# A change to a kernel

A Trainium2 kernel in Tile. Each change is traced through the code before it is run; then its result is given, and at the end why.

## The inputs

From the reference program:

~~~python
D_MODEL = 2048
BATCH = 1
SEQ = 256
DEPTH = 1
CHUNK = 64
N_MIXERS = 2
EPS = 1e-6
GLA_HEADS = 4
GLA_KEY_WIDTH = D_MODEL // 2
GLA_VAL_WIDTH = D_MODEL
GLA_DK = GLA_KEY_WIDTH // GLA_HEADS
GLA_DV = GLA_VAL_WIDTH // GLA_HEADS
GLA_GATE_RANK = 16
GLA_GATE_TEMP = 16.0
GLA_IN_WIDTH = 2 * GLA_KEY_WIDTH + 2 * GLA_VAL_WIDTH + GLA_GATE_RANK
S5_WIDTH = D_MODEL // 2
S5_GROUP = 16
S5_GROUPS = S5_WIDTH // S5_GROUP
S5_STATE = 64
S5_DT_MIN = 1e-3
S5_DT_MAX = 1e-1
S5_EIG_CLIP = -1e-4
MLP_HIDDEN = 4 * D_MODEL
kernel_name = "hybrid_gla_s5_stream_block"
~~~

The reference program's inputs, by name, type and shape:

~~~text
x: float32 [1, 256, 2048]
gla_norm: float32 [1, 2048]
gla_w_in: float32 [1, 2048, 6160]
gla_w_gate_up: float32 [1, 16, 1024]
gla_b_gate: float32 [1, 1024]
gla_o_norm: float32 [1, 512]
gla_w_out: float32 [1, 2048, 2048]
s5_norm: float32 [0, 2048]
s5_w_in: float32 [0, 2048, 1024]
s5_lam_re: float32 [0, 64, 64]
s5_lam_im: float32 [0, 64, 64]
s5_log_dt: float32 [0, 64]
s5_b_re: float32 [0, 64, 64, 16]
s5_b_im: float32 [0, 64, 64, 16]
s5_c_re: float32 [0, 64, 16, 64]
s5_c_im: float32 [0, 64, 16, 64]
s5_d: float32 [0, 1024]
s5_w_out: float32 [0, 1024, 4096]
mlp_norm: float32 [1, 2048]
mlp_w_up: float32 [1, 2048, 8192]
mlp_w_down: float32 [1, 8192, 2048]
final_norm: float32 [2048]
~~~

## The kernel

This version passes the check below. Parts that the changes do not touch are left out, as marked.

~~~python
from collections import deque
from contextlib import ExitStack, contextmanager
import concourse.bass as bass
import concourse.tile as tile
from concourse import mybir
from concourse._compat import with_exitstack
from concourse.masks import make_identity
F32 = mybir.dt.float32
F32R = mybir.dt.float32r
AF = mybir.ActivationFunctionType
ALU = mybir.AluOpType
P = 128
T = 256
NT = T // P
X_FORMED = (0, 1, 4)
D = 2048
KT = D // P
HEADS = 4
DK = 256
DV = 512
KEYW = HEADS * DK
RANK = 16
CHUNK = 64
GATE_TEMP = 16.0
HID = 8192
EPS = 1e-6
G = 1024
GT = 512
WMAX = G + RANK
SLOT = 1088
WRAP = 16
ROW = 320
CUT = 12
OFF = 48
EVEN = (5, 6)
MR = 2 * GT
ROUNDS = HID // MR
WARM = 8
FINE = 3
@with_exitstack
def tile_gla_mlp(ctx, tc, x, xt, cols, w_vg, w_in, w_gate, w_out, w_up, w_down, final_norm, out):
    nc = tc.nc
    const = ctx.enter_context(tc.tile_pool(name="const", bufs=1))
    big = ctx.enter_context(tc.tile_pool(name="big", bufs=2))
    mid = ctx.enter_context(tc.tile_pool(name="mid", bufs=1))
    shared = ctx.enter_context(tc.tile_pool(name="shared", bufs=1))
    wpool = ctx.enter_context(tc.tile_pool(name="wpool", bufs=5))
    tmp = ctx.enter_context(tc.tile_pool(name="tmp", bufs=2))
    st = ctx.enter_context(tc.tile_pool(name="st", bufs=3))
    psum = ctx.enter_context(tc.tile_pool(name="psum", bufs=1, space=bass.MemoryType.PSUM))
    dram = ctx.enter_context(tc.tile_pool(name="dram", bufs=1, space=bass.MemoryType.DRAM))
    acc_free, aux_free = deque(range(6)), deque([6, 7])
    def psum_bank(i, name="acc"):
        return psum.tile([P, 512], F32, tag=f"b{i}", name=name)
    def acc_banks(n):
        acc_free.rotate(-n)
        return [psum_bank(acc_free[k - n]) for k in range(n)]
    def aux_bank():
        aux_free.rotate(-1)
        return psum_bank(aux_free[-1], "aux")
    side, jobs = deque(), deque()
    def pump(n=1):
        with tc.issue_after(last_hi[0].ins), tc.issue_after(last_lo[0].ins):
            for _ in range(n):
                if side:
                    side.popleft()()
            if jobs:
                jobs.popleft()()
    def flush():
        while side:
            side.popleft()()
    last_mm, newest, ordered = [None], [None], [False]
    last_load, last_hi, last_lo, last_sum, last_end = [None], [None], [None], [None], [None]
    def copy_hi(to, raw):
        with ExitStack() as order:
            if last_end[0]:
                order.enter_context(tc.issue_after(last_end[0]))
            if ordered[0]:
                order.enter_context(tc.issue_after(last_hi[0].ins))
            last_hi[0] = nc.scalar.copy(to, raw)
    def slots():
        return [wpool.tile([P, SLOT], F32R, tag=i, name=i) for i in ("hi", "lo")]
    def parts(raw, n, to, pieces=None):
        hi, lo = to
        for s in (slice(*p) for p in pieces or [(0, n)]):
            copy_hi(hi[:, s], raw[:, s])
            with ExitStack() as order:
                if last_sum[0]:
                    order.enter_context(tc.issue_after(last_sum[0]))
                last_lo[0] = nc.vector.tensor_tensor(lo[:, s], raw[:, s], hi[:, s].bitcast(F32), op=ALU.subtract)
        return hi, lo
    n_raw = [None]
    def raw_tile():
        if n_raw[0] is not None:
            n_raw[0] += 1
            if n_raw[0] % 7 == 0:
                return wpool.tile([P, G], F32, tag="more", name="raw", bufs=1)
        return wpool.tile([P, WMAX], F32, tag="raw", name="raw", bufs=6)
    def weights(src, n, pieces=None, room=None, gap=None):
        to = room or slots()
        raw = raw_tile()
        loads, pieces = pieces or ([(0, n)], [(0, n)])
        for s in (slice(*p) for p in loads):
            dst = raw[:, s]
            if len(src.shape) == 3:
                dst = dst.rearrange("p (i c) -> p i c", i=2)
                with ExitStack() as order:
                    if n_raw[0] == 7:
                        order.enter_context(tc.issue_after(last_load[0].ins))
                    last_load[0] = nc.sync.dma_start(out=dst, in_=src)
                between = SLOT - OFF - 2 * GT if gap else 0
                to = [a[:, OFF - between : OFF + 2 * GT + between].rearrange("p (i c) -> p i c", i=2)[:, :, between:] for a in to]
                copy_hi(to[0], dst)
                with ExitStack() as order:
                    if last_sum[0]:
                        order.enter_context(tc.issue_after(last_sum[0]))
                    last_lo[0] = nc.vector.tensor_tensor(to[1], dst, to[0].bitcast(F32), op=ALU.subtract)
                return to
            else:
                last_load[0] = (nc.sync if last_load[0] else nc.scalar).dma_start(out=dst, in_=src[:, s])
        return parts(raw, n, to, pieces)
    def halves(o, x, w, first, last):
        n = w.shape[-1]
        for c in range(0, n, T) if n % T == 0 else (0,):
            m = slice(c, c + T) if n % T == 0 else slice(0, n)
            newest[0] = nc.tensor.matmul(o[:, m], x, w[:, m], start=first and c == 0, stop=last, skip_group_check=True).ins
    def natural(row, source, n, cuts, pumps=1, ahead=None, order=range(KT)):
        acc = acc_banks(NT * len(cuts))
        acc = [acc[t * len(cuts) : (t + 1) * len(cuts)] for t in range(NT)]
        for step, kt in enumerate(order):
            wh, wl = weights(source(kt), n, ahead and ahead(kt))
            terms = lambda t: [(row(kt, t)[x], (wh, wl)[y]) for x, y in ((0, 0), (0, 1), (1, 0))]
            if ahead and step == 0:
                for c, (lo, hi) in enumerate(cuts):
                    for i in (0, 2, 1):
                        for t in range(NT):
                            s, w = terms(t)[i]
                            halves(acc[t][c], s, w[:, lo:hi], i == 0, False)
            else:
                odd = [c for c, (lo, hi) in enumerate(cuts) if (hi - lo) % T]
                for group in ([c for c in range(len(cuts)) if c not in odd], odd):
                    for t in range(NT):
                        for i, (s, w) in enumerate(terms(t)):
                            for c in group:
                                lo, hi = cuts[c]
                                halves(acc[t][c], s, w[:, lo:hi], step == 0 and i == 0, step == KT - 1 and i == 2)
            if step < KT - 1:
                pump(pumps)
        return acc
    def pair_of(w, kp, c0, even):
        return weights(w[2 * kp * P : 2 * (kp + 1) * P, c0 : c0 + GT].rearrange("(i p) c -> p i c", p=P), 2 * GT, gap=kp in even)
    def turned(row, w, c0, even=(0,), acc=None):
        acc = acc or acc_banks(GT // P // 2)
        for kp in range(KT // 2):
            wh, wl = pair_of(w, kp, c0, even)
            for i in range(2):
                kt = 2 * kp + i
                ah, al = row(kt)
                for j in range(GT // P):
                    s = slice(j * P, (j + 1) * P)
                    o = acc[j // 2][:, j % 2 * T : (j % 2 + 1) * T]
                    for n, (u, m) in enumerate(((wh, ah), (wh, al), (wl, ah))):
                        nc.tensor.matmul(
                            o, u[:, i, s], m, start=kt == 0 and n == 0 and j % 2 == 0,
                            stop=kt == KT - 1 and n == 2, skip_group_check=True,
                        )
                if kt < KT - 1:
                    pump()
        return acc
    def weight_sums(u):
        nc.vector.tensor_tensor(u[:, 2], u[:, 0], u[:, 2], op=ALU.subtract)
        return nc.vector.tensor_tensor(u[:, 1::2], u[:, 1::2], u[:, 2:3].to_broadcast([P, 2, T]), op=ALU.subtract)
    MADE_OUT = ((1, 1), (2, 1), (3, 1), (3, 6))
    MADE_DOWN = ()
    MADE_AT = ((2,), (4,), (2,), (10,))
    made = {}
    def make_sums(key, src):
        made[key] = dram.tile([2, P, G], F32, tag=f"made{len(made)}", name="made")
        raw, to = [], []
        def high():
            raw.append(raw_tile()[:, :G])
            with tc.issue_after(last_load[0].ins):
                last_load[0] = nc.sync.dma_start(out=raw[0].rearrange("p (i c) -> p i c", i=2), in_=src)
            u = raw[0].rearrange("p (f s) -> p f s", f=4)
            nc.vector.tensor_tensor(u[:, 0], u[:, 0], u[:, 1], op=ALU.add)
            weight_sums(u)
            to.extend(slots())
            nc.scalar.copy(to[0][:, :G], raw[0])
            nc.gpsimd.dma_start(out=made[key][0], in_=to[0][:, :G].bitcast(F32))
        def low():
            nc.vector.tensor_tensor(to[1][:, :G], raw[0], to[0][:, :G].bitcast(F32), op=ALU.subtract)
            nc.gpsimd.dma_start(out=made[key][1], in_=to[1][:, :G].bitcast(F32))
        return high, low
    def make_all():
        pair = lambda w, c0, g: w[c0 : c0 + 2 * P, g * GT : (g + 1) * GT].rearrange("(i p) c -> p i c", p=P)
        todo = [make_sums((None, g, kp), pair(w_out, 2 * kp * P, g)) for g, kp in MADE_OUT]
        todo += [make_sums((ROUNDS - 1, g, kp), pair(w_down, (ROUNDS - 1) * MR + 2 * kp * P, g)) for g, kp in MADE_DOWN]
        for places in MADE_AT:
            now = [lambda: None] * (KT - 1)
            for at in places:
                now[at], now[at + 1] = todo.pop(0)
            yield now
    S3, S2, S1, S4, A12, A11, A22, A21 = range(8)
    def form_sums(f, tt):
        tt(f[:, S3], f[:, A21], f[:, A11], ALU.subtract)
        tt(f[:, S2 : S1 + 1], f[:, A22 : A22 + 1].to_broadcast([P, 2, P]), f[:, 0::7], ALU.add)
        tt(f[:, S4], f[:, A12], f[:, S2], ALU.subtract)
# ... lines 208 to 210 left out
    def then_mm():
        with ExitStack() as order:
            if last_mm[0]:
                order.enter_context(tc.issue_after(last_mm[0]))
            yield
        last_mm[0] = newest[0]
    made_o = []
    def group(src_of, banks, sum_ids, order, summed, between, row, at_of, combine, put, filled=True, ready_of=lambda kp: None, rows_of={}):
# ... lines 219 to 223 left out
        def product(bank, o, a, w, n, last=False):
            for x in a[: 2 - n]:
                for d in range(0, w.shape[-1], T):
                    newest[0] = nc.tensor.matmul(
                        bank[:, o + d : o + d + T], x, w[:, d : d + T],
                        start=(not filled or bank in sums_banks) and bank.name not in begun, stop=last, skip_group_check=True,
                    ).ins
                    begun.add(bank.name)
        def products(these, w, last=False):
            with then_mm():
                for n in range(2):
                    for bank, o, a, c in these:
                        product(bank, o, a, w[n][:, c], n, last and n == 1)
        for step, kp in enumerate(order):
# ... lines 238 to 241 left out
            if ready is not None:
                if not made_o:
                    made_o.extend(big.tile([P, 4 * G + 64], F32R, tag="C", name="pre")[:, : 4 * G].rearrange("p (b i c) -> b p i c", b=2, i=2))
# ... lines 245 to 255 left out
            else:
                last_load[0] = nc.sync.dma_start(out=raw.rearrange("p (i c) -> p i c", i=2), in_=src)
            w = parts(raw, 2 * GT, slots(), [(T * by, 2 * GT)])
            if by:
                if not sums_banks:
                    sums_banks.extend(psum_bank(i) for i in sum_ids)
                at = at_of(kp)
                p16, p57 = sums_banks
# ... lines 264 to 277 left out
            if by:
                def pending(u=raw, at=at, final=kp == [k for k in order if k in summed][-1], to=ready):
                    if not to:
                        to = slots()
                        for a in range(2):
                            copy_hi(*(x.rearrange("p (f s) -> p f s", f=4)[:, a::2] for x in (to[0][:, :G], u)))
# ... lines 284 to 292 left out
    HALF = [(0, 512), (512, 1024)]
    def even_at(a, b):
        order = [kt for kt in range(KT) if kt not in EVEN]
        order.insert(a, EVEN[0])
        order.insert(b, EVEN[1])
        return order
    def rows(w, c0, n=G, r0=0):
        return lambda kt: w[r0 + kt * P : r0 + (kt + 1) * P, c0 : c0 + n]
    colt = const.tile([P, 44], F32, name="colt")
# ... lines 302 to 306 left out
    ones = const.tile([P, P], F32, name="ones")
# ... lines 308 to 311 left out
    one = const.tile([P, 1], F32, name="one")
    nc.scalar.copy(one, ones[:, :1])
    ident = const.tile([P, P], F32, name="ident")
    make_identity(nc, ident)
    mhalf = const.tile([P, 33], F32, name="mhalf")[:, :1]
    nc.gpsimd.memset(mhalf, -0.5)
    zz = big.tile([P, 2, 8, T], F32, tag="C", name="zz")
    kab = big.tile([P, 2, 8, T], F32, tag="C", name="kab")
    xs = [
        [
            big.tile([P, n * ROW + 64], F32R, tag=k + i, name="x" + k, bufs=1)[:, OFF : OFF + n * ROW].rearrange("p (k t) -> p k t", t=ROW)
# ... lines 323 to 326 left out
    def x_row(kt, lo, hi):
        return [a[:, kt - CUT * (kt >= CUT), lo:hi] for a in xs[kt >= CUT]]
    stream_x = lambda kt: x_row(kt, WRAP, WRAP + T)
    xe_gt = mid.tile([P, 4 * T], F32R, tag="ee", name="xe_gt")
    xe = xe_gt[:, : 2 * T].rearrange("p (i k s) -> p i k s", i=2, k=2)
    def plain_x(kt, t):
        return x_row(kt, t * P, (t + 1) * P)
    def row_x(kt, t):
        if kt in EVEN and t == 0:
            return [xe[:, i, EVEN.index(kt)] for i in range(2)]
        return plain_x(kt, t)
    def wrap_input(part, lo, hi):
        h, l = (a[:, lo:hi] for a in xs[part])
        nc.scalar.copy(h[:, :, T : T + WRAP], h[:, :, :WRAP].bitcast(F32))
        nc.vector.tensor_copy(l[:, :, T : T + WRAP], l[:, :, :WRAP].bitcast(F32))
    def from_bank(dst, bank):
        b = bank.rearrange("p (i t) -> p i t", i=2)
        nc.scalar.copy(dst[:, :, WRAP:T], b[:, :, : T - WRAP])
        nc.vector.tensor_copy(dst[:, :, :WRAP], b[:, :, T - WRAP :])
# ... lines 346 to 351 left out
        if kt in x_loads:
# ... lines 353 to 366 left out
    def split_input(kt):
        if kt == KT - 1:
            wrap_input(0, 0, CUT)
        h, l = x_row(kt, 0, T)
        nc.scalar.activation(h, xr[:, kt, :], AF.Copy, scale=g1(kt))
        nc.vector.scalar_tensor_tensor(l, xr[:, kt, :], g1(kt), h.bitcast(F32), op0=ALU.mult, op1=ALU.subtract)
        if kt in EVEN:
            i = EVEN.index(kt)
            nc.scalar.copy(xe[:, 0, i], h[:, :P].bitcast(F32))
            nc.vector.tensor_copy(xe[:, 1, i], l[:, :P].bitcast(F32))
    shared.tile([P, OFF], F32, tag="shift", name="shift")
    x_forms = {kp: shared.tile([P, G], F32R, tag=f"h{i}", name="xf").rearrange("p (i f s) -> p i f s", i=2, f=4) for i, kp in enumerate(X_FORMED)}
    class Halves(dict):
        def __getitem__(self, at):
            p, t, c = at
            i = c.start // G
            return self.get((t, i))[p, c.start - i * G : c.stop - i * G]
    h = Halves()
    GR = 64 + RANK
    wgu = mid.tile([GR, KEYW], F32, tag="db", name="wgu")
    wgs = mid.tile([GR, KEYW + 64], F32R, tag="qt", name="wgs")[:, OFF : OFF + KEYW]
    r1 = const.tile([P, NT], F32, name="r1")
    r1k = const.tile([P, NT], F32, name="r1k")
    def clear_gate():
        nc.gpsimd.memset(wgu, 0.0)
        nc.gpsimd.memset(gn, 0.0)
    def load_x(t, half):
        c = slice(half * G, (half + 1) * G)
        with tc.issue_after(last_load[0].ins):
            nc.sync.dma_start(out=k_rows[:, t, c], in_=x[t * P : (t + 1) * P, c])
    def load_h(t, half):
        h[t, half] = shared.tile([P, G], F32, tag=f"h{2 * half + t}", name="h")
        with tc.issue_after(last_load[0].ins):
            nc.sync.dma_start(out=h.get((t, half)), in_=x[t * P : (t + 1) * P, half * G : (half + 1) * G])
    def load_gate():
        for p in (0, 32, 64):
            with tc.issue_after(last_load[0].ins):
                nc.sync.dma_start(out=wgu[p : p + RANK, :], in_=w_gate)
    k_rows = kab.rearrange("p t b c -> p t (b c)")
    ms1 = st.tile([P, NT], F32, name="ms1", bufs=1)
    def rsqrt(dst, ms):
        nc.gpsimd.tensor_tensor(dst, ms, mhalf, op=ALU.pow)
    def token_ssq(t):
        nc.scalar.activation(k_rows[:, t], k_rows[:, t], AF.Square, accum_out=ms1[:, t : t + 1])
    def token_rsqrt():
        nc.vector.tensor_scalar(ms1, ms1, 1.0 / D, EPS, op0=ALU.mult, op1=ALU.add)
        for t in range(NT):
            rsqrt(r1[:, t : t + 1], ms1[:, t : t + 1])
        nc.vector.tensor_scalar(r1k, r1, DK ** -0.5, None, op0=ALU.mult)
    def split_gate():
        nc.scalar.copy(wgs, wgu)
        nc.vector.tensor_tensor(wgs[64:GR, :], wgu[64:GR, :], wgs[64:GR, :].bitcast(F32), op=ALU.subtract)
    nothing = lambda: None
    def make_x(kp):
        f = in_forms(wpool.tile([P, G], F32, tag="more", name="form", bufs=1))
        for i in range(2):
            kt = 2 * kp + i
            nc.scalar.activation(f[:, A12 + 1 - i :: 2], xr[:, kt, :].rearrange("p (t s) -> p t s", t=NT), AF.Copy, scale=g1(kt))
        form_sums(f, lambda o, x, y, op: nc.vector.tensor_tensor(o, x, y, op=op))
        sh, sl = (x_forms[kp][:, i] for i in range(2))
        nc.scalar.copy(sh, f[:, :A12])
        nc.vector.tensor_tensor(sl, f[:, :A12], sh.bitcast(F32), op=ALU.subtract)
    x_jobs = [nothing] * 5 + [lambda kp=kp: make_x(kp) for kp in X_FORMED[:2]] + [nothing]
    side.extend([clear_gate] + x_jobs + [load_gate, lambda: (load_x(0, 0), make_x(X_FORMED[2])), lambda: load_x(0, 1)])
    side.extend([lambda: (load_x(1, 0), load_x(1, 1), split_gate())])
    side.extend([lambda: token_ssq(0), lambda: (token_ssq(1), token_rsqrt())])
    vh = big.tile([P, NT, D], F32R, tag="B", name="vh")
    vl = big.tile([P, NT, D], F32R, tag="B", name="vl")
    gn = tmp.tile([P, NT, GR], F32, tag="t512", name="gn", bufs=1)
    def put_v(bank, n, t, c0):
        nc.scalar.activation(vh[:, t, c0 : c0 + n], bank[:, :n], AF.Copy, scale=r1[:, t : t + 1])
        nc.vector.scalar_tensor_tensor(
            vl[:, t, c0 : c0 + n], bank[:, :n], r1[:, t : t + 1],
            vh[:, t, c0 : c0 + n].bitcast(F32), op0=ALU.mult, op1=ALU.subtract,
        )
    acc = natural(plain_x, rows(w_vg, 0, WMAX), WMAX, cuts, ahead=input_tile)
    flush()
    wrap_input(1, 0, KT - CUT)
    for t in range(NT):
        put_v(acc[t][0], 512, t, 0)
# ... lines 447 to 452 left out
    dq = const.tile([P, 8, 2], F32, name="dq")
# ... lines 454 to 457 left out
    def turn_gate():
        b = acc_banks(1)[0]
        for t in range(NT):
            nc.tensor.transpose(b[:GR, t * P : (t + 1) * P], gn[:, t, :], ident)
        nc.scalar.copy(gt, b[:GR, :T])
        m = slice(32, 32 + RANK)
        nc.vector.tensor_tensor(gt[m, :], b[m, :T], gt[m, :].bitcast(F32), op=ALU.subtract)
    def gate_logits(i):
        b = acc_banks(1)[0]
        for j in range(2):
            c = 2 * i + j
            nc.tensor.matmul(b[:, j * T : (j + 1) * T], wgs[:, c * P : (c + 1) * P], gt, start=True, stop=True)
        for j in range(2):
            c = 2 * i + j
            o = slice(c * T, (c + 1) * T)
            s = b[:, j * T : (j + 1) * T]
            nc.scalar.activation(z0[:, o], s, AF.Abs, bias=bg(c))
            nc.vector.tensor_scalar(z1[:, o], s, bg(c), 0.0, op0=ALU.add, op1=ALU.min)
    def part(i):
        return slice(i * KEYW, (i + 1) * KEYW), slice(4 * i, 4 * i + 4)
    def gate_exp():
        nc.scalar.activation(z0, z0, AF.Exp, scale=-1.0)
    def gate_ln():
        nc.scalar.activation(z0, z0, AF.Ln, bias=1.0)
    def gate_log(i):
        o, _ = part(i)
        nc.vector.tensor_tensor(z1[:, o], z1[:, o], z0[:, o], op=ALU.subtract)
    def gate_scan(c):
        for lo, hi, before in ((0, P, 0.0), (T - CHUNK, T, 0.0), (P, T - CHUNK, zz[:, 0, c, T - 1 :])):
            nc.vector.tensor_tensor_scan(
                zz[:, 0, c, lo:hi], ones[:, : hi - lo], zz[:, 1, c, lo:hi], before, op0=ALU.mult, op1=ALU.add
            )
    def gate_spans(i):
        _, c = part(i)
        end = z0c[:, c, 1:3, CHUNK - 1 :].to_broadcast([P, 4, 2, P])
        nc.vector.tensor_tensor(z1v[:, c], end, z0v[:, c], op=ALU.subtract)
    def gate_spans_even():
        nonlocal db
        db = mid.tile([P, 8, 2, CHUNK], F32, tag="db", name="db")
        end = z0c[:, :, 0::3, CHUNK - 1 :].to_broadcast([P, 8, 2, CHUNK])
        nc.vector.tensor_tensor(db, end, z0c[:, :, 0::3, :], op=ALU.subtract)
    def gate_decays():
        nc.scalar.activation(z1, z1, AF.Exp, scale=1.0 / GATE_TEMP)
    def gate_decays_even():
        nc.scalar.activation(db, db, AF.Exp, scale=1.0 / GATE_TEMP)
        nc.scalar.activation(dq, z0v[:, :, 1, CHUNK - 1 :: CHUNK], AF.Exp, scale=1.0 / GATE_TEMP)
# ... lines 504 to 510 left out
    for g in gate:
        side.extend([g, nothing])
    def decay_k(c):
        kc = kab[:, 0, c].rearrange("p (b s) -> p b s", b=4)
        kb = kab[:, 1, c, :P].rearrange("p (b s) -> p b s", b=2)
        nc.vector.tensor_tensor(kb, kc[:, 0::3], db[:, c], op=ALU.mult)
        nc.vector.tensor_tensor(kab[:, 0, c], kab[:, 0, c], zz[:, 1, c], op=ALU.mult)
    for half in range(2):
        acc = turned(stream_x, w_in, KEYW + half * GT, even=(0,) if half else (2, 3), acc=None if half else [aux_bank(), aux_bank()])
        for b in range(2):
            c0 = 4 * half + 2 * b
            from_bank(kab[:, 0, c0 : c0 + 2], acc[b])
    side.extend([lambda c=c: decay_k(c) for c in range(8)])
    QW = T + 3 * CHUNK
    qt = mid.tile([P, 8, QW], F32, tag="qt", name="qt")
    def extend_q(c):
        nc.scalar.copy(qt[:, c, T : T + CHUNK], qt[:, c, CHUNK:P])
        nc.vector.tensor_tensor(
            qt[:, c, T + CHUNK :].rearrange("p (b s) -> p b s", b=2),
            qt[:, c, P:T].rearrange("p (b s) -> p b s", b=2),
            dq[:, c, :].unsqueeze(2).to_broadcast([P, 2, CHUNK]),
            op=ALU.mult,
        )
    make = make_all()
    for half in range(2):
        jobs.extend(next(make))
        acc = turned(stream_x, w_in, half * GT, even=())
        for b in range(2):
            c0 = 4 * half + 2 * b
            from_bank(qt[:, c0 : c0 + 2], acc[b])
        side.extend([lambda c=c: extend_q(c) for c in range(4 * half, 4 * half + 4)])
    at = big.tile([P, 2, HEADS, 3 * P + 64], F32R, tag="C", name="at")
    ath, atl = ([at[:, i, hd, OFF : OFF + 3 * P] for hd in range(HEADS)] for i in range(2))
    def scores(hd, banks=None):
        ba, bb = banks or (aux_bank(), aux_bank())
        c0 = 2 * hd
        def mm(o, k, q):
            for c in range(2):
                newest[0] = nc.tensor.matmul(o, kab[:, k[0], c0 + c, k[1] : k[1] + P], q(qt[:, c0 + c]), start=c == 0, stop=c == 1).ins
        mm(bb[:, P:T], (1, 0), lambda q: q[:, :T].rearrange("p (b s) -> p b s", b=4)[:, 0::3])
        mm(ba[:, CHUNK:T], (0, 0), lambda q: q[:, T:])
        mm(bb[:, :P], (0, P), lambda q: q[:, P:T])
        a_h, a_l = ath[hd], atl[hd]
        first, last = slice(0, CHUNK), slice(CHUNK, P)
        for t, parts, b, src, dst, n in (
            (0, slice(0, P), ba, CHUNK, CHUNK, 3 * CHUNK),
            (0, first, bb, P, 0, CHUNK),
            (1, slice(0, P), bb, 0, T, CHUNK),
            (1, last, bb, T - CHUNK, T + CHUNK, CHUNK),
        ):
            o = slice(dst, dst + n)
            nc.scalar.activation(a_h[parts, o], b[parts, src : src + n], AF.Copy, scale=r1[parts, t : t + 1])
            nc.vector.scalar_tensor_tensor(
                a_l[parts, o], b[parts, src : src + n], r1[parts, t : t + 1], a_h[parts, o].bitcast(F32),
                op0=ALU.mult, op1=ALU.subtract,
            )
        for a in (a_h, a_l):
            nc.gpsimd.memset(a[last, :CHUNK].bitcast(F32), 0.0)
            nc.gpsimd.memset(a[first, T + CHUNK :].bitcast(F32), 0.0)
    comb_x = shared.tile([P, 4, T], F32, tag="h3", name="comb")
    shared.tile([P, 64 - OFF], F32, tag="shift_end", name="shift_end")
    ordered[0] = True
    newest[0] = None
    x_banks = [list(acc_free)[i : i + 2] for i in (0, 4)]
    x_sums = list(acc_free)[2:4]
    def two_scores(hd):
        spare = [psum_bank(i, "aux") for i in x_banks[1]]
        scores(hd)
        scores(hd + 1, spare)
    def x_group(n, c0, order, summed, between, put, rows_of={}):
        def combine(p16, p57):
            tt = nc.vector.tensor_tensor
            nc.scalar.copy(comb_x[:, 1::2], two(p16))
            nc.scalar.copy(comb_x[:, 0::2], two(p57))
            tt(comb_x[:, 3], comb_x[:, 1], comb_x[:, 3], op=ALU.add)
            tt(comb_x[:, 0], comb_x[:, 0], comb_x[:, 3], op=ALU.subtract)
            tt(comb_x[:, 3], comb_x[:, 3], comb_x[:, 2], op=ALU.add)
            tt(comb_x[:, 2], comb_x[:, 0], comb_x[:, 2], op=ALU.subtract)
        def put_all(banks):
            for t in range(NT):
                o = comb_x[:, 2 * t : 2 * t + 2]
                nc.vector.tensor_tensor(o, two(banks[t]), o, op=ALU.add)
                put(o.rearrange("p f s -> p (f s)"), t)
        def at_of(kp):
            def at(k):
                if k < A12:
                    return [x_forms[kp][:, i, k] for i in range(2)]
                t, i = divmod((A11, A12, A21, A22).index(k), 2)
                return plain_x(2 * kp + i, t)
            return at
        def row(kt, t):
            return (row_x if (kt, t) in [(2 * kp + i, t) for kp in rows_of for t, i in rows_of[kp][:1]] else plain_x)(kt, t)
        group(
            lambda kp: w_in[2 * kp * P : 2 * (kp + 1) * P, c0 : c0 + GT], [psum_bank(i) for i in x_banks[n % 2]], x_sums,
            order, summed, between, row, at_of, combine, put_all, filled=False, rows_of=rows_of,
        )
    V0 = (5, 6, 2, 0, 4, 3, 1, 7), (0, 4, 1)
    V1 = (2, 5, 0, 3, 4, 6, 1, 7), (0, 4, 1)
    G0 = (2, 5, 0, 3, 4, 6, 1, 7), (0, 4, 1)
    G1 = (2, 0, 5, 4, 3, 1, 6, 7), (0, 4, 1)
    FIRST = {2: ((0, 1), (0, 0), (1, 0), (1, 1)), 3: ((0, 0), (0, 1), (1, 0), (1, 1))}
    now = next(make)
    rest = [side.popleft() for _ in range(len(side))]
    at_of_v = lambda c: lambda bank, t: put_v(bank, 512, t, G + c)
    between = {
        0: lambda: [f() for f in rest[0:2]], 2: lambda: [f() for f in rest[2:4]],
        1: lambda: two_scores(0), 4: lambda: two_scores(2),
    }
    x_group(0, 3 * KEYW, *V0, {i: lambda i=i: (between.get(i, nothing)(), now[i]()) for i in range(8)}, at_of_v(0), FIRST)
    x_group(1, 3 * KEYW + GT, *V1, {}, at_of_v(GT), {2: FIRST[2]})
    on = big.tile([P, NT, D], F32, tag="C", name="on")
    def attend(hd, t):
        o = aux_bank()
        blocks = [(0, 0)] if t == 0 else [(0, P), (1, T)]
        vs = slice(hd * DV, (hd + 1) * DV)
        n = 0
        for src, lo in blocks:
            a_h, a_l = (a[hd][:, lo : lo + P] for a in (ath, atl))
            for s, v in ((a_h, vh), (a_h, vl), (a_l, vh)):
                halves(o, s, v[:, src, vs], n == 0, n == 3 * len(blocks) - 1)
                n += 1
        ss = st.tile([P, 1], F32, tag="oss", name="oss")
        sq = tmp.tile([P, DV], F32, tag="t512", name="sq", bufs=1)
        nc.scalar.activation(sq, o, AF.Square, scale=r1k[:, t : t + 1], accum_out=ss)
        nc.vector.tensor_scalar(ss, ss, 1.0 / DV, EPS, op0=ALU.mult, op1=ALU.add)
        rs = st.tile([P, 1], F32, tag="ors", name="ors")
        rsqrt(rs, ss)
        nc.vector.tensor_scalar(on[:, t, vs], o, r1k[:, t : t + 1], rs, op0=ALU.mult, op1=ALU.mult)
    attends = [lambda hd=hd, t=t: attend(hd, t) for hd in range(HEADS) for t in range(NT)]
    def gate_x(c0):
        def put(s, t):
            nc.scalar.activation(s, s, AF.Silu, scale=r1[:, t : t + 1])
            nc.vector.tensor_tensor(on[:, t, c0 : c0 + GT], on[:, t, c0 : c0 + GT], s, op=ALU.mult)
        return put
    x_group(2, 4 * KEYW, *G0, {i + 1: f for i, f in enumerate(attends[:6])}, gate_x(0), {2: FIRST[2]})
    x_group(3, 4 * KEYW + GT, *G1, {i: f for i, f in enumerate(attends[6:])}, gate_x(GT))
    acc_free.clear()
    acc_free.extend(x_banks[0] + x_sums + x_banks[1])
    jobs.extend(next(make))
    oth = otl = None
    some = mid.tile([P, 7, 512], F32, tag="qt", name="some")
    def gate_out(acc, c0):
        for c in range(2):
            for t in range(NT):
                lo = c0 + 512 * c
                s = some[:, 2 * c + t]
                nc.scalar.activation(s, acc[t][c], AF.Silu, scale=r1[:, t : t + 1])
                nc.vector.tensor_tensor(on[:, t, lo : lo + 512], on[:, t, lo : lo + 512], s, op=ALU.mult)
    FORMED = (0, 1, 6, 7)
    raw_forms = [in_forms(some[:, 4:6].rearrange("p a b -> p (a b)")), in_forms(mid.tile([P, G], F32, tag="db", name="form"))]
    def turn_pair(kp, bank, gain, to):
        raw_form = raw_forms[kp % 2]
        for i in range(2):
            s = bank[:, i * T : (i + 1) * T].rearrange("p (t s) -> p t s", t=NT)
            nc.scalar.activation(raw_form[:, A12 + 1 - i :: 2], s, AF.Copy, scale=gain(2 * kp + i))
        form_sums(raw_form, lambda o, x, y, op: nc.vector.tensor_tensor(o, x, y, op=op))
        nc.scalar.copy(to[0], raw_form)
        nc.vector.tensor_tensor(to[1], raw_form, to[0].bitcast(F32), op=ALU.subtract)
    def turn(src, row, gain, q, forms_of=None, banks=None):
        bs = banks or [aux_bank(), aux_bank()]
        for i in range(4):
            kt, b, o = 4 * q + i, bs[i // 2], i % 2 * T
            for t in range(NT):
                newest[0] = nc.tensor.matmul(
                    b[:, o + t * P : o + (t + 1) * P], src[:, t, kt * P : (kt + 1) * P], ident, is_transpose=True,
                    start=i % 2 == t == 0, stop=i % 2 == t == 1, skip_group_check=True,
                ).ins
        for kp in (2 * q, 2 * q + 1):
            if forms_of and kp in FORMED:
                turn_pair(kp, bs[kp - 2 * q], gain, forms_of(kp))
                continue
            for kt in (2 * kp, 2 * kp + 1):
                i = kt - 4 * q
                b, o = bs[i // 2], i % 2 * T
                s = b[:, o : o + T].rearrange("p (t s) -> p t s", t=NT)
                dh, dl = row(kt)
                nc.scalar.activation(dh, s, AF.Copy, scale=gain(kt))
                nc.vector.scalar_tensor_tensor(dl, s, gain(kt), dh.bitcast(F32), op0=ALU.mult, op1=ALU.subtract)
    once_x = lambda kt, t: (plain_x if kt == EVEN[1] else row_x)(kt, t)
    oth, otl = (big.tile([P, KT * T + 192], F32R, tag="B", name="ot" + i) for i in "hl")
    of_pairs = big.tile([P, 4 * G + 64], F32R, tag="C", name="of")[:, OFF:-16].rearrange("p (b i f s) -> p b i f s", b=2, i=2, f=8)
    BOTH = (4, 5)
    def forms_o(kp):
        if kp < 2:
            return [of_pairs[:, kp, i] for i in range(2)]
        c = (12 * T + OFF + 128, OFF)[kp - 6]
        return [in_forms(a[:, c : c + G]) for a in (oth, otl)]
    def place_o(kt):
        e = BOTH[0]
        if kt in BOTH:
            return e * T + 64 + (kt - e) * (T + 64), P + OFF
        return kt * T + (OFF if kt < e else OFF + 128), P
    def row_o(kt, t):
        if kt // 2 in FORMED:
            return [a[:, (A11, A21)[t] - kt % 2] for a in forms_o(kt // 2)]
        o, d = place_o(kt)
        return [a[:, o + t * d : o + t * d + P] for a in (oth, otl)]
    def turned_o(kt):
        o, d = place_o(kt)
        return [a[:, o : o + 2 * d].rearrange("p (t s) -> p t s", t=NT)[:, :, :P] for a in (oth, otl)]
    gain_o = lambda kt: go(kt % 4)
    def turns(src, row, gain, q0):
        return [f for q in (q0, q0 + 1) for f in (nothing, lambda q=q: turn(src, row, gain, q))]
    out_banks = {}
    def begin_out(g):
        for t in range(NT):
            out_banks[g, t] = bank = psum_bank(out_ids[2 * (g % 2) + t])
            nc.scalar.copy(bank, h[:, t, g * GT : (g + 1) * GT])
    def spare_out(g):
        return [psum_bank(out_ids[2 * (1 - g % 2) + t], "aux") for t in range(NT)]
    side.extend([nothing] * 2 + [lambda: (
        turn(on, turned_o, gain_o, 0, forms_o),
        turn(on, turned_o, gain_o, 1, forms_o, [psum_bank(i, "aux") for i in r_banks[4:]]),
    )])
    side.extend([nothing] + [lambda i=i: load_h(i % 2, i // 2) for i in range(4)] + [nothing] * 2 + [lambda: begin_out(0)])
    r_banks = list(acc_free)
    out_ids = r_banks[4:] + r_banks[:4]
    acc = natural(once_x, rows(w_in, 5 * KEYW), G, HALF, order=even_at(3, 5))
    flush()
    gate_out(acc, G)
    hs = const.tile([P, NT, 4], F32, name="hs")
    GROUPS = D // GT
    comb = some[:, 0:3].rearrange("p a b -> p (a b)").rearrange("p (f s) -> p f s", f=6)
    def out_group(g, order, summed, between):
        def combine(p16, p57):
            tt = nc.vector.tensor_tensor
            nc.scalar.copy(comb[:, 1:3], two(p16))
            nc.scalar.copy(comb[:, 0:4:3], two(p57))
            tt(comb[:, 2], comb[:, 1], comb[:, 2], op=ALU.add)
            tt(comb[:, 0], comb[:, 0], comb[:, 2], op=ALU.subtract)
            tt(comb[:, 4], comb[:, 0], comb[:, 3], op=ALU.subtract)
            tt(comb[:, 5], comb[:, 2], comb[:, 3], op=ALU.add)
        def put(banks):
            for t in range(NT):
                o = h[:, t, g * GT : (g + 1) * GT].rearrange("p (f s) -> p f s", f=2)
                nc.vector.tensor_tensor(o, two(banks[t]), comb[:, 4 * t : 4 * t + 2], op=ALU.add)
        def at_of(kp):
            f = forms_o(kp)
            return lambda k: [a[:, k] for a in f]
        group(
            lambda kp: w_out[2 * kp * P : 2 * (kp + 1) * P, g * GT : (g + 1) * GT], [out_banks[g, t] for t in range(NT)], out_ids[4:],
            order, summed, between, row_o, at_of, combine, put, ready_of=lambda kp: made.get((None, g, kp)),
        )
    def ssq_h(g):
        for t in range(NT):
            sq = tmp.tile([P, GT], F32, tag="t512", name="sq", bufs=1)
            nc.scalar.activation(sq, h[:, t, g * GT : (g + 1) * GT], AF.Square, accum_out=hs[:, t, g : g + 1])
    ORDER = (3, 0, 2, 1, 4, 7, 6, 5), (1, 3, 7, 2, 0, 6, 4, 5)
    newest[0] = None
    ordered[0] = True
    out_group(0, ORDER[0], FORMED, {
        1: lambda: (turn(on, turned_o, gain_o, 2), turn(on, turned_o, gain_o, 3, forms_o, spare_out(0))),
        3: lambda: begin_out(1),
    })
    hth, htl = (big.tile([P, KT, T], F32R, tag="A" + i, name="h" + i, bufs=1) for i in "hl")
    turned_h = lambda kt: [a[:, kt, :].rearrange("p (t s) -> p t s", t=NT) for a in (hth, htl)]
    for g in range(1, GROUPS):
        out_group(g, ORDER[1], FORMED if g == 3 else (0, 1, 7), {
            2: lambda: turn(h, turned_h, g2, g - 1), 4: lambda: ssq_h(g - 1),
            **({3: lambda: begin_out(g + 1)} if g + 1 < GROUPS else {}),
        })
    sums = [big.tile([P, 4, T], F32, tag="E" + i, name="sums", bufs=1) for i in "hl"]
    sums += [mid.tile([P, 4, T], F32, tag=i, name="sums") for i in ("db", "ee")]
    r2 = const.tile([P, NT], F32, name="r2")
    def scale2():
        ssq_h(GROUPS - 1)
        ms2 = st.tile([P, NT], F32, name="ms2")
        nc.vector.reduce_sum(ms2, hs, axis=mybir.AxisListType.X)
        nc.vector.tensor_scalar(ms2, ms2, 1.0 / D, EPS, op0=ALU.mult, op1=ALU.add)
        for t in range(NT):
            rsqrt(r2[:, t : t + 1], ms2[:, t : t + 1])
    def scale2_diagonals():
        for t in range(NT):
            nc.vector.tensor_scalar(free_work[:, t * P : (t + 1) * P], ident, r2[:, t : t + 1], None, op0=ALU.mult)
    def last_turn():
        b = psum_bank(others[-1], "row")
        with then_mm():
            for t in range(NT):
                c = slice(t * P, (t + 1) * P)
                newest[0] = nc.tensor.matmul(b[:, c], ones, free_work[:, c], start=True, stop=True).ins
        with then_mm():
            turn(h, turned_h, g2, 3)
        nc.scalar.copy(r2row, b[:, :T])
    side.extend([nothing] * 3 + [scale2, nothing, scale2_diagonals] + [nothing] * 2 + [last_turn])
    KP = MR // P // 2
    work = mid.tile([P, 2 * G + T], F32, tag="qt", name="work")
    form, free_work, r2row = (work[:, slice(*c)] for c in ((0, G), (G, 2 * G), (2 * G, 2 * G + T)))
    acts = [[None] * (KP // 2) for _ in range(ROUNDS)]
    def order_of(m):
        return range(GROUPS)[:: 1 if m % 2 else -1]
    def by_sums(m, g, kp):
        if m == ROUNDS - 1:
            return (g, kp) in ((0, 2), (0, 3), (1, 2))
        return m < ROUNDS - 2 or g != order_of(m)[-1] or kp == 1
    LEAD = KT + 2
    UPS = ROUNDS * MR // GT * KT // 2
    firsts, others = list(acc_free)[:2], list(acc_free)[2:]
    free = deque([*firsts, *aux_free, *others])
    def matmul(o, x, w, first, last):
        newest[0] = nc.tensor.matmul(o, x, w, start=first, stop=last, skip_group_check=True).ins
    def up():
        ended = deque()
        n_steps = [0]
        def piece():
            if ended:
                with tc.issue_after(last_lo[0].ins), tc.issue_after(last_hi[0].ins):
                    ended.popleft()()
                if n_steps[0] == UPS:
                    last_end[0], last_sum[0] = (i or j for i, j in zip(newest_form, (last_end[0], last_sum[0])))
        for m in range(ROUNDS):
            for q in range(MR // GT):
                taken = [free.popleft() for _ in range(2)]
                acc = [psum_bank(i, "up") for i in taken]
                even = ((4,), (0,))[q] if m == 0 else (6,) if (m, q) in ((ROUNDS // 2 - 1, 0), (ROUNDS - 1, 1)) else ()
                for kp in range(KT // 2):
                    yield from up_step(acc, m * MR + q * GT, kp, even)
                    n_steps[0] += 1
                    piece()
                    yield
                if m == 0:
                    flush()
                ended.extend(ends(m, q, acc, taken))
        while ended:
            yield
            piece()
            yield
    def up_step(acc, c0, kp, even):
        w = pair_of(w_up, kp, c0, even)
        def products(i, n):
            for j in range(GT // P):
                k = 1 - j % 2
                o = acc[j // 2][:, k * T : (k + 1) * T]
                for a in ((hth, htl), (hth,))[n]:
                    matmul(
                        o, w[n][:, i, j * P : (j + 1) * P], a[:, 2 * kp + i],
                        kp == i == n == 0 and a is hth and j % 2 == 0, kp == KT // 2 - 1 and n == 1,
                    )
        for i in range(2):
            with then_mm():
                products(i, 0)
            if 2 * kp + i < KT - 1:
                pump()
        yield
        with then_mm():
            for i in (1, 0) if kp in even else (0, 1):
                products(i, 1)
    newest_form = [None, None]
    def on_act(i):
        newest_form[0] = i.ins
    def on_vector(i):
        newest_form[1] = i.ins
    def ends(m, q, acc, taken):
        act = big.tile([P, 4 * G + 64], F32R, tag="BC"[q], name="act")[:, OFF:-16]
        acts[m][q] = act = act.rearrange("p (b i f s) -> p b i f s", b=2, i=2, f=8)
        normal = []
        def start():
            normal.extend(normalized(acc[b], free_work[:, b * 2 * T : (b + 1) * 2 * T]) for b in range(2))
            free.extend(taken)
        make = lambda b: forms(m, 2 * q + b, normal[b])
        split = lambda b: form_parts(m, 2 * q + b, act[:, b])
        if m == ROUNDS - 1 and q == MR // GT - 1:
            return [lambda: (start(), make(0)), lambda: split(0), lambda: make(1), lambda: split(1)]
        if q == 0:
            return [start, lambda: make(0), lambda: split(0), lambda: make(1), lambda: split(1)]
        return [start, lambda: make(0), lambda: (split(0), make(1)), lambda: split(1)]
    def normalized(bank, s):
        s = s.rearrange("p (i t) -> p i t", i=2)
        on_vector(nc.vector.scalar_tensor_tensor(
            s, bank.rearrange("p (i t) -> p i t", i=2), 0.0, r2row.unsqueeze(1).to_broadcast([P, 2, T]),
            op0=ALU.max, op1=ALU.mult,
        ))
        return s
    form = form.rearrange("p (f s) -> p f s", f=8)
    ways_of = lambda m, kp: {by_sums(m, g, kp) for g in range(GROUPS)}
    def forms(m, kp, s):
        f = form
        on_act(nc.scalar.activation(
            f[:, A12:].rearrange("p (t i) s -> p i t s", t=2), s.rearrange("p i (t s) -> p i t s", t=2), AF.Square
        ))
        if True in ways_of(m, kp):
            form_sums(f, lambda o, x, y, op: on_vector(nc.vector.tensor_tensor(o, x, y, op=op)))
    def form_parts(m, kp, act):
        ways = ways_of(m, kp)
        some = slice(0 if True in ways else A12, 8 if False in ways else A21)
        x = form[:, some].rearrange("p f s -> p (f s)")
        oh, ol = (act[:, i, some].rearrange("p f s -> p (f s)") for i in range(2))
        on_act(nc.scalar.copy(oh, x))
        on_vector(nc.vector.tensor_tensor(ol, x, oh.bitcast(F32), op=ALU.subtract))
    def stationary(m, kp, f):
        return [acts[m][kp // 2][:, kp % 2, i, f] for i in range(2)]
# ... lines 901 to 903 left out
    def copy_end(to, src):
        with tc.issue_after(last_hi[0].ins), ExitStack() as order:
            if last_end[0]:
                order.enter_context(tc.issue_after(last_end[0]))
            last_end[0] = nc.scalar.copy(to, src).ins
    def going_on(bank, src):
        copy_end(bank, src)
        used.add(bank.name)
        return bank
    P16, B32, P57, BX4 = range(4)
    def home(k, g):
        if k in (P16, P57):
            return sums[g][:, 1:3] if k == P16 else sums[g][:, 0::3]
        return h[:, k // 2, g * GT : (g + 1) * GT].rearrange("p (f s) -> p f s", f=2)
    def begin(k, g):
        i = free.popleft()
        bank = psum_bank(i)
        if k in (B32, BX4) or g in begun:
            copy_end(two(bank), home(k, g))
            used.add(bank.name)
        return i, bank
    cuts = [HALF, [(0, 512), (512, 768), (768, 1024)]]
    acc = [[], []]
    def last_banks(t, cs=slice(0, 2)):
        for lo, hi in cuts[t][cs]:
            acc[t].append(going_on(psum_bank(free.popleft())[:, : hi - lo], h[:, t, G + lo : G + hi]))
    def settle(*ks):
        for k in ks:
            late.pop(k, lambda: None)()
# ... lines 933 to 951 left out
                def products(n, these, w, banks=banks, last=last):
                    with then_mm():
                        for k, o, a, c in these:
                            bank = banks[k][1]
                            for x in a[: 2 - n]:
                                for d in range(0, c.stop - c.start, T):
                                    matmul(
                                        bank[:, o + d : o + d + T], x, w[n][:, c.start + d : c.start + d + T],
                                        bank.name not in used, last and n == 1,
                                    )
                                    used.add(bank.name)
# ... lines 963 to 1048 left out
                def end(k, i, bank, g=g):
                    copy_end(home(k, g), two(bank))
                    free.append(i)
# ... lines 1052 to 1055 left out
    def combine(g):
        e = sums[g]
        tt = lambda o, x, y, op: lambda: nc.vector.tensor_tensor(e[:, o], e[:, x], e[:, y], op=op)
        def put(t):
            hv = h[:, t, g * GT : (g + 1) * GT].rearrange("p (i s) -> p i s", i=2)
            nc.vector.tensor_tensor(hv, hv, e[:, :2], op=ALU.add)
        return [
            tt(2, 1, 2, ALU.add), tt(0, 0, 2, ALU.subtract), lambda: put(0),
            tt(1, 2, 3, ALU.add), tt(0, 0, 3, ALU.subtract), lambda: put(1),
        ]
# ... lines 1066 to 1072 left out
    fb = mid.tile([P, D], F32, tag="qt", name="fb")
    nc.scalar.dma_start(out=fb, in_=final_norm.unsqueeze(0).to_broadcast([P, D]))
    hf = big.tile([P, NT, D], F32, tag="Ah", name="hf", bufs=1)
    fs = const.tile([P, NT, 6], F32, name="fs")
    n_fs = [0] * NT
    def square(t, src):
        n = src.shape[-1]
        sq = tmp.tile([P, 512], F32, tag="t512", name="sqf", bufs=1)
        nc.scalar.activation(sq[:, :n], src, AF.Square, accum_out=fs[:, t, n_fs[t] : n_fs[t] + 1])
        n_fs[t] += 1
    def times_gain(t, src, lo):
        n = src.shape[-1]
        nc.vector.tensor_tensor(hf[:, t, lo : lo + n], src, fb[:, lo : lo + n], op=ALU.mult)
    def finish(t, lo, n):
        src = h[:, t, lo : lo + n]
        square(t, src)
        times_gain(t, src, lo)
    KL = MR // P
    LAST, ROOM = 6, 2
    room = big.tile([P, 2, ROOM, G], F32R, tag="Al", name="room", bufs=1)
    def last_step(kt, w, t, c):
        lo, hi = cuts[t][c]
        a = stationary(ROUNDS - 1, kt // 2, (A11, A21)[t] - kt % 2)
        for i, (x, y) in enumerate(((0, 0), (0, 1), (1, 0))):
            halves(acc[t][c], a[x], w[y][:, lo:hi], False, kt == KL - 1 and i == 2)
    side.extend([lambda t=t: finish(t, 0, 512) for t in range(NT)])
    held = []
    for kt in range(KL):
# ... lines 1101 to 1121 left out
    for t in range(NT):
        for c, (lo, hi) in enumerate(cuts[t]):
# ... lines 1124 to 1130 left out
            some = st.tile([P, 1], F32, tag="some", name="some")
# ... lines 1132 to 1134 left out
            sf = st.tile([P, 1], F32, tag="sf", name="sf")
# ... lines 1136 to 1138 left out
        rf = st.tile([P, 1], F32, tag="rf", name="rf")
# ... lines 1140 to 1147 left out
def kernel(**inputs):
# ... lines 1149 to 1153 left out
    def of(name):
        return _np.asarray(inputs[name])
    order = [0, 1, 3, 2]
    x = of("x").reshape(-1, CHUNK, D)[order].reshape(T, D)
    w_in = of("gla_w_in").reshape(D, -1)
# ... lines 1159 to 1173 left out
    for name, a in given.items():
        a = _np.ascontiguousarray(a)
        arrays[f"in_{name}"] = a
        args.append(nc.dram_tensor(f"in_{name}", a.shape, _mybir.dt.from_np(a.dtype), kind="ExternalInput").ap())
    args.append(nc.dram_tensor("out_0", (T, D), _mybir.dt.float32, kind="ExternalOutput").ap())
# ... lines 1179 to 1183 left out
~~~

## The check

Each version is built for the chip and then run in the instruction-level simulator with its race detector on. The run must end, and the outputs must be finite and agree with the reference within bounds. A version can fail by a data race, a semaphore race, a deadlock, NaN or inf, wrong values, a read of memory that it has not written, or a refusal by the build. The simulator fills memory that was never written with NaN and refuses most reads of bytes that still belong to an earlier tile. Tile gives a tile its slot at its first write; tiles of one tag take their slots in the order in which the code first writes them, while other ready work may be reordered; a deadlock over slots is found when the kernel is built.

## Change 1, to the kernel above

~~~diff
--- before.py
+++ after.py
@@ -170,9 +170,9 @@
     def weight_sums(u):
         nc.vector.tensor_tensor(u[:, 2], u[:, 0], u[:, 2], op=ALU.subtract)
         return nc.vector.tensor_tensor(u[:, 1::2], u[:, 1::2], u[:, 2:3].to_broadcast([P, 2, T]), op=ALU.subtract)
-    MADE_OUT = ((1, 1), (2, 1), (3, 1), (3, 6))
+    MADE_OUT = ((1, 1), (2, 1), (2, 6), (3, 1), (3, 6))
     MADE_DOWN = ()
-    MADE_AT = ((2,), (4,), (2,), (10,))
+    MADE_AT = ((1, 6, 11), (2,), (10,))
     made = {}
     def make_sums(key, src):
         made[key] = dram.tile([2, P, G], F32, tag=f"made{len(made)}", name="made")
@@ -532,13 +532,23 @@
             op=ALU.mult,
         )
     make = make_all()
-    for half in range(2):
-        jobs.extend(next(make))
-        acc = turned(stream_x, w_in, half * GT, even=())
-        for b in range(2):
-            c0 = 4 * half + 2 * b
-            from_bank(qt[:, c0 : c0 + 2], acc[b])
-        side.extend([lambda c=c: extend_q(c) for c in range(4 * half, 4 * half + 4)])
+    jobs.extend(next(make))
+    acc = acc_banks(4)
+    for kt in range(KT):
+        wh, wl = weights(rows(w_in, 0)(kt), G, room=[a[:, OFF : OFF + G] for a in slots()])
+        xh, xl = stream_x(kt)
+        for j in range(8):
+            o = acc[j // 2][:, j % 2 * T : (j % 2 + 1) * T]
+            for n, (u, m) in enumerate(((wh, xh), (wh, xl), (wl, xh))):
+                nc.tensor.matmul(
+                    o, u[:, j * P : (j + 1) * P], m, start=kt == 0 and n == 0 and j % 2 == 0,
+                    stop=kt == KT - 1 and n == 2, skip_group_check=True,
+                )
+        if kt < KT - 1:
+            pump()
+    for b in range(4):
+        from_bank(qt[:, 2 * b : 2 * b + 2], acc[b])
+    side.extend([lambda c=c: extend_q(c) for c in range(8)])
     at = big.tile([P, 2, HEADS, 3 * P + 64], F32R, tag="C", name="at")
     ath, atl = ([at[:, i, hd, OFF : OFF + 3 * P] for hd in range(HEADS)] for i in range(2))
     def scores(hd, banks=None):
@@ -613,7 +623,7 @@
     rest = [side.popleft() for _ in range(len(side))]
     at_of_v = lambda c: lambda bank, t: put_v(bank, 512, t, G + c)
     between = {
-        0: lambda: [f() for f in rest[0:2]], 2: lambda: [f() for f in rest[2:4]],
+        0: lambda: [f() for f in rest[0:4]], 2: lambda: [f() for f in rest[4:8]],
         1: lambda: two_scores(0), 4: lambda: two_scores(2),
     }
     x_group(0, 3 * KEYW, *V0, {i: lambda i=i: (between.get(i, nothing)(), now[i]()) for i in range(8)}, at_of_v(0), FIRST)
@@ -765,7 +775,7 @@
     hth, htl = (big.tile([P, KT, T], F32R, tag="A" + i, name="h" + i, bufs=1) for i in "hl")
     turned_h = lambda kt: [a[:, kt, :].rearrange("p (t s) -> p t s", t=NT) for a in (hth, htl)]
     for g in range(1, GROUPS):
-        out_group(g, ORDER[1], FORMED if g == 3 else (0, 1, 7), {
+        out_group(g, ORDER[1], FORMED if g > 1 else (0, 1, 7), {
             2: lambda: turn(h, turned_h, g2, g - 1), 4: lambda: ssq_h(g - 1),
             **({3: lambda: begin_out(g + 1)} if g + 1 < GROUPS else {}),
         })
~~~

### Trace

1. Hunks in order.
   - `MADE_OUT` gains `(2, 6)`, and `MADE_AT` goes from four entries to three: `((1, 6, 11), (2,), (10,))`. This touches the DRAM tags `made0..made4`, the `raw` and `hi`/`lo` slots, and the keys of `made`.
   - The two Q halves through `turned` become one loop over 16 `kt` with `acc_banks(4)`. It touches four PSUM banks, `qt`, `slots()`, `side` and `jobs`.
   - `between` takes `rest[0:4]` and `rest[4:8]` in place of `[0:2]` and `[2:4]`.
   - `out_group` uses `FORMED` for g = 2 as well, so pair 6 is multiplied in summed form there.

2. Generator count. `next(make)` is now called once before the Q loop, once as `now = next(make)`, and once in `jobs.extend(next(make))` before the last `natural`. That is three calls for three entries. `todo` has 5 items, and the places take 3 + 1 + 1 = 5: (1,1), (2,1), (2,6), then (3,1), then (3,6). No `StopIteration` and no pop from an empty list.

3. Job positions. `now` has length 15. Places 1, 6 and 11 fill 1–2, 6–7 and 11–12, without overlap. The new loop pumps when `kt < KT - 1`, which is 15 pumps, so all three high/low pairs run. `x_group` takes `now[i]` for i in 0..7, and place 2 fills 2 and 3. Place 10 in `natural` fills 10 and 11. Every key is written before the out groups.

4. Weight shapes. `rows(w_in, 0)(kt)` is `w_in[kt*128:(kt+1)*128, 0:1024]`, two-dimensional. `weights` therefore takes the `else` load with `dst = raw[:, 0:1024]`, which fits a `WMAX` = 1040 raw tile and a `G` = 1024 `more` tile. `room` is a non-empty list, so `to = room`. Each view covers columns 48..1072 of 1088. `parts` writes all 1024 columns, and the matmuls read `u[:, j*128:(j+1)*128]` up to j = 7, column 1024. Every byte read has been written.

5. Does the 2-D path lose an ordering? The 3-D path adds `issue_after(last_load[0].ins)` only at `n_raw[0] == 7`. Sixteen 3-D K loads precede Q. If the counter starts before K, 7 is passed inside K; its start is in left-out lines. That edge only places a load in the queue. The dependency from DMA to copy is tracked on the tile either way, so data order does not rest on it.

6. Arithmetic and layout. Before, half 1 with j = 0 used column 512 and wrote `qt[:, 4]`. Now j = 4 uses column 512, bank `acc[2]` offset 0, and `from_bank(qt[:, 4:6], acc[2])`. For j = 7, column 896 goes to `acc[3]` offset 256, then `qt[:, 7]`. The rotated token window `stream_x(kt)` and `from_bank` are unchanged, so the values land in the same places.

7. Accumulation bits. At kt = 0, j = 0, n = 0, `start` is true, and the bank's bits clear over 128 partitions. The next two products add to columns 0..255. At j = 1 `start` is false and the bits of columns 256..511 are clear, so the first product overwrites, as the Trainium skill's PSUM page describes for two groups with disjoint columns. At j = 2 a new bank starts. At kt = 7 no flag is set and all products add. At kt = 15, n = 2 only `stop` is set. No open group is cleared.

8. Banks. The first `natural` takes six, `turn_gate` and four `gate_logits` take five if each runs once, K half 1 takes two, and Q takes four. The old Q took 2 + 2 = 4. With that count Q gets banks 1, 2, 3, 4 and `acc_free` ends as [5,0,1,2,3,4], as before. `x_banks` = [5,0] and [3,4], and the sums are [1,2]. Banks 1..4 are read by `from_bank` before later tiles take them, and Tile orders that release.

9. Slots for `make_sums`. `high` takes a raw tile and a hi/lo pair after kt = 1. One main `weights` follows, and then `low` writes `to[1]`. First writes of tag `lo` are then main kt 2, then `to[1]`. With 5 buffers a pair held across one step blocks nothing: the earlier users' matmuls do not depend on `low`. The place in `natural` has the same one-weight spacing. `high`/`low` hold their raw tile for about one call. No cycle is visible.

10. Does `rest` hold exactly the eight `extend_q`? Q now has 15 pumps instead of 30. `side` after the first `flush` receives 2·len(`gate`) entries, K pops 30, then 8 `decay_k` are added and Q pops 15. Full draining needs 2·len(`gate`) + 8 ≤ 45, so len(`gate`) ≤ 18. The defined gate steps, one call each, are 1 + 4 + 1 + 1 + 2 + 8 + 2 + 1 + 1 + 1 = 22. Two scans per entry would give 18 and drain with one pump to spare; single entries would leave seven, and `rest[8:]` would be dropped. The list is in the left-out lines 504–510, so its grouping is not shown. This remains open.

11. If `side` is drained, the order holds. `rest[0:4]` is `extend_q(0..3)` at step 0, and `two_scores(0)` at step 1 reads `qt` 0..3. `rest[4:8]` at step 2 is `extend_q(4..7)`, and `two_scores(2)` at step 4 reads 4..7. `dq` and `db` come from gate entries queued ahead of both.

12. Group g = 2 with `FORMED`. `ORDER[1]` holds 1 and 6, and both `made` keys exist. `forms_o(6)` reads `oth`/`otl` at 12·256 + 48 + 128 = 3248, up to 4272, below 4288. `turn_pair` wrote it before g = 1. `made_o` has two views, and g = 3 already used kp 1 and 6 in this same order; the choice of view is in left-out lines of `group`. Tile tracks a re-load of a view against its readers. For g = 2 `begin_out(3)` fills `out_ids[2..3]`, apart from the sums in `out_ids[4:]`.

13. DRAM order. Each `made` tile is written by two GpSimd DMAs and read back far later. Queue order alone would not guarantee landing, since completion needs the semaphore; the tile is a Tile DRAM tile, so that wait is generated.

14. Weighing. Index arithmetic, banks, flags and generator counts close. The riskiest new access is the `scores` read of `qt[:, c, T:]`, closed by `0: lambda: [f() for f in rest[0:4]]` provided `side` drains. The slices widened from four to eight fit exactly the eight `extend_q` entries. Should the unseen list be longer, the first failure would be reads of unwritten `qt` columns. The printed lines lean towards a pass.

Verdict before the run: it passes the check (chance of passing: 69 in 100).

### Result

The version read memory that it had not written, or went out of bounds.

~~~text
RuntimeError: Attempt to read data for sbuf tensor qt_1277 (id: 129) accessed memory that's potentially conflicting with
  - wgs_115 (line 387, id: 22)
~~~

## Trying a fix

Step 10 left this open: 15 Q pumps do not drain `side`, so `rest` exceeds eight and `rest[8:]` drops trailing `extend_q` entries. `scores(0)` then reads `qt[:, c, T:]`, still bytes of `wgs`, the earlier tile of tag `qt`. Every entry of `rest` must run.

~~~diff
--- before.py
+++ after.py
@@ -624,5 +624,5 @@
     at_of_v = lambda c: lambda bank, t: put_v(bank, 512, t, G + c)
     between = {
-        0: lambda: [f() for f in rest[0:4]], 2: lambda: [f() for f in rest[4:8]],
+        0: lambda: [f() for f in rest[:-4]], 2: lambda: [f() for f in rest[-4:]],
         1: lambda: two_scores(0), 4: lambda: two_scores(2),
     }
~~~

The last eight entries are always `extend_q(0..7)`, so `rest[-4:]` is the second four and `rest[:-4]` holds everything queued before them, including any leftover `decay_k`. Both slices precede the `scores` that need them, and `zz` is read before `at` takes its slot. The remaining risk is a hidden fault in the extra `made` pair `(2, 6)` or in the left-out lines of `group`; the patch itself claims no new slot or bank. Chance of passing: 85 in 100.

The patched version passed the check.

The passing run confirms the cause: with exactly eight entries in `rest`, both slices would equal the failing ones, so `rest` was longer. The patch cures the fault and adds no ordering beyond need. It gives up spreading the leftovers: all run in one batch with the first four `extend_q`. That the `between` entries run in step order rests on left-out lines of `group`. The try names only the entries that `rest[8:]` drops; the read in `scores(0)` comes from `rest[0:4]`, where leftovers took the places of `extend_q` entries that the first heads need. The hunk with `(2, 6)` was not tested alone, and the patched version was not run on a chip.

## Why change 1 failed

A queue whose remainder is cut by fixed indices from its front must have been popped so far that the slices hold every entry that still has to run, each ahead of its reader. Before the change two Q loops popped 15 each, with four `extend_q` queued between them. With 22 gate calls at one entry each (likely; the list is left out), 22 entries fell to 7, rose to 11 and drained, so `rest` held just four. By the same count the merged loop leaves `decay_k(1..7)` at the head of `rest`: `rest[0:4]` holds no `extend_q`, `rest[4:8]` holds only `extend_q(0)`, and `two_scores(0)` comes before any of them.

A chip would be harmed (not run): by the code, the score matmuls would use stale bytes as queries, and the dropped `extend_q` calls are never emitted.

The trace in hindsight. The forecast was wrong. Step 10 reached the mechanism: one loop of 15 pumps in place of 30 pops, and `2·len(gate) + 8 ≤ 45`. It counted 22 gate calls and seven leftovers, then set beside this an unsupported grouping of two scans per entry that would just drain, and left the matter open. Step 11 continued with "If `side` is drained", and step 14 said the printed lines "lean towards a pass", which is false: the only count that the printed functions give, 22, points to failure. Step 14's statement that the slices "fit exactly the eight `extend_q` entries" is false too, since `rest` was longer than eight.

Running the same count on the passing kernel would have helped. Its budget before `rest` is 60 pops against `2·len(gate) + 12`, which permits up to 24 entries, so 22 fits there and not the new limit of 18. The old kernel therefore gave no reason to assume 18. The symptom that step 14 named for a longer list, reads of unwritten `qt` columns, matches the message.

To carry over. When a change alters how often a queue of deferred work is filled or popped, as by merging loops, recount entries and pops up to every place that slices the remainder by fixed indices. If the count from the defined calls overruns, treat the dropped or late writers as the leading forecast.
